# Four-sublayer trunk: convolution module, two feed-forward layers, gated delta network

A Trainium2 kernel in Tile, and a series of changes to it. Each change is traced through the code, then its result is given.

The kernel keeps the residual as sixteen [128, 256] tiles and runs a convolution module, a feed-forward layer, a delta network and a second feed-forward layer over it, each behind a norm. Weights arrive by DMA as `raw` tiles, and ScalarE and VectorE split them into `hi` and `lo` parts that TensorE multiplies with activations split the same way, accumulating in PSUM banks. In the convolution module, depthwise taps are shared among TensorE, ScalarE, VectorE and GpSimd, and a layer norm over channels feeds the `pw2` products, whose first five columns run together, with the first chunk of their weights prefetched. Every buffer is a tile with a tag and a fixed number of slots, and the semaphores are derived from tile accesses. `issue_after`, `high_priority` and `manual_schedule` only steer the order of issue.

## The inputs

The reference program's inputs, by name, type and shape:

~~~text
x: float32 [1, 256, 2048]
mix_norm: float32 [2, 2048]
ffn_norm: float32 [2, 2048]
final_norm: float32 [2048]
cv_w_pw1: float32 [1, 2048, 4096]
cv_b_pw1: float32 [1, 4096]
cv_w_dw: float32 [1, 31, 2048]
cv_b_dw: float32 [1, 2048]
cv_ln_g: float32 [1, 2048]
cv_ln_b: float32 [1, 2048]
cv_w_pw2: float32 [1, 2048, 2048]
cv_b_pw2: float32 [1, 2048]
dn_w_in: float32 [1, 2048, 12416]
dn_w_conv: float32 [1, 5, 8192]
dn_a_log: float32 [1, 2, 32]
dn_dt_bias: float32 [1, 2, 32]
dn_norm_w: float32 [1, 128]
dn_w_out: float32 [1, 4096, 2048]
ffn_w_gate_up: float32 [2, 2048, 11264]
ffn_w_down: float32 [2, 5632, 2048]
~~~

## The kernel

This version passes the check below. Parts that the changes do not touch are left out, as marked.

~~~python
from contextlib import ExitStack, nullcontext
import concourse.bass as bass
import concourse.tile as tile
from concourse import mybir
from concourse._compat import with_exitstack
F32 = mybir.dt.float32
F32R = mybir.dt.float32r
AF = mybir.ActivationFunctionType
ALU = mybir.AluOpType
AX = mybir.AxisListType
P = 128
S = 256
D = 2048
KD = D // P
FFN = 5632
KF = FFN // P
NKH = 16
NVH = 32
TAPS = 31
CK = 8
CS = 4
NEG = -1.0e30
PSB = {"lin": 3, "sum": 1, "a": 1, "b": 2, "g": 1}
HP = 550
OUT0 = 26
LAST = 2500
ORDER = "q0 zzz q1 zzzzzzzz q2 v0 q3 zzz v1 q4 v2 q5 zzz v3 q6 v4 q7 zzz v5 v6 zzzz v7 zzzzzzzz".split()
LAG = 6
STEP = 3
CHAIN = 1200
FIRST = 4
SHIFTED = 6
NPE = [5] * 12 + [6, 6, 6, 12]
NPOOL = [11] * 12 + [11, 11, 11, 6]
NDIAG = 16
WP = 800
RAW = 3
HI = 4
XB = 7
FIRSTS = 5
PRE = 5
FILL = 0
MORE = 2
PAR = {}
_n = 0
for _name, _w in (
    ("mixn", 2 * KD), ("ffnn", 2 * KD), ("finn", KD), ("bpw1", 2 * KD),
    ("bdw", KD), ("lng", KD), ("lnb", KD), ("bpw2", KD), ("wcv", 64 * 5), ("nw", 1),
    ("alog", 1), ("dtb", 1), ("wdw", KD * TAPS),
):
    PAR[_name] = _n
    _n += _w
NPAR = _n
CST = {}
NRES = PAR["wdw"]
_n = 0
for _name, _w in (
# ... lines 58 to 63 left out
NCST = _n
def fv(ap, off, *dims):
    return bass.AP(ap.tensor, ap.offset + off, [list(ap.ap[0]), *[list(d) for d in dims]])
class Trunk:
    def __init__(self, ctx, tc, x, par, cst, pw1, pw2, win, wout, gu, dn, out):
        self.ctx, self.tc, self.nc = ctx, tc, tc.nc
        self.x, self.par_d, self.cst_d, self.out = x, par, cst, out
        self.pw1, self.pw2, self.win, self.wout, self.gu, self.dn = pw1, pw2, win, wout, gu, dn
        nc = self.nc
        pool = lambda name, **kw: ctx.enter_context(tc.tile_pool(name=name, bufs=1, **kw))
        self.cp = pool("const")
        self.wp = pool("weights")
        self.sp = pool("small")
        self.xp = pool("acts")
        self.ps = pool("psum", space=bass.MemoryType.PSUM)
        self.uid = 0
        self.pending = None
        self.tasks = None
        self.ahead = self.more = None
        self.split_ahead = []
        self.more_raw, self.five = RAW, None
        self.turn = False
        self.parts, self.nsplit = None, 0
        self.cst = self.cp.tile([P, NCST], F32, name="cst_sb")
        self.par = self.cp.tile([P, NRES], F32, name="par_sb")
        self.dram = pool("scratch", space=bass.MemoryType.DRAM)
        self.h_d = self.dram.tile([P, KD, S], F32, name="h_d")
    def new_h(self):
        self.hs = ExitStack()
        hp = self.hs.enter_context(self.tc.tile_pool(name=self.nm("resid"), bufs=1))
        self.h = [hp.tile([P, S], F32, tag=f"h{k}", name=self.nm(f"h{k}")) for k in range(KD)]
    def load_h(self, src, a=0, b=KD):
        for k in range(a, b):
            self.nc.sync.dma_start(self.h[k], src[:, k, :])
    def load_first(self, srcs):
        nc = self.nc
# ... lines 100 to 112 left out
        self.ahead = [raws[: len(srcs)], raws[len(srcs) :]]
    def free_h(self):
        self.hs.close()
    def nm(self, base):
        self.uid += 1
        return f"{base}_{self.uid}"
    def c(self, name, i=0, n=None):
        w = n if n is not None else 1
        return self.cst[:, CST[name] + i : CST[name] + i + w]
    def mat(self, name):
        return self.cst[:, CST[name] : CST[name] + P]
    def p(self, name, i=0):
        return self.par[:, PAR[name] + i : PAR[name] + i + 1]
    def raw_tile(self):
        self.turn = not self.turn
        if self.five is not None:
            self.turn = self.five % 5 in (1, 3)
            self.five += 1
        pool = self.more if self.more is not None and self.turn else self.wp
        return pool.tile([P, CK * P], F32, tag="raw", bufs=self.more_raw if pool is self.more else RAW, name=self.nm("raw"))
    def raw_weights(self, src, k0, n):
        raw = self.raw_tile()
        self.raw_dma = self.nc.sync.dma_start(raw[:, : n * P], src[:, k0 * P : (k0 + n) * P])
        return raw
    def halves(self, raw, i, n, pool=None):
        nc = self.nc
        r = raw[:, i * P : (i + n) * P]
        self.nsplit += 1
        bufs = XB if pool else HI
        if self.parts is not None and self.nsplit % 3 == 0:
            pool, bufs = self.parts, MORE
        hi, lo = ((pool or self.wp).tile([P, CS * P], F32R, tag=t, bufs=bufs, name=self.nm(t))[:, : n * P] for t in ("hi", "lo"))
        with self.tc.high_priority(WP):
            nc.scalar.copy(hi, r)
            nc.vector.tensor_tensor(lo, r, hi.bitcast(F32), op=ALU.subtract)
        return [(hi[:, x * P : (x + 1) * P], lo[:, x * P : (x + 1) * P]) for x in range(n)]
    def products(self, srcs, kt, acts, wide=False, tags=("lin",), pool=None, order=None):
        nc = self.nc
        order = order or range(kt)
        accs = [self.ps.tile([P, 512], F32, tag=t, bufs=PSB[t], name=self.nm("acc")) for t in tags]
        for k0 in range(0, kt, CK):
            n = min(CK, kt - k0)
            raws = self.ahead.pop(0) if self.ahead else [self.raw_weights(s, k0, n) for s in srcs]
            for i in range(0, n, CS):
                m = min(CS, n - i)
                ws = [self.split_ahead.pop(0) if self.split_ahead else self.halves(r, i, m, pool) for r in raws]
                for x in range(k0 + i, k0 + i + m):
                    k = order[x]
                    a = acts[k]
                    first, last = x == 0, x == kt - 1
                    for acc, w in zip(accs, ws):
                        hi, lo = w[k - k0 - i]
                        if wide:
                            if not first:
                                nc.tensor.matmul(acc[:, S:], lo, a[:, :S], start=False, stop=False)
                            nc.tensor.matmul(acc, hi, a, start=first, stop=last)
                            if first:
                                nc.tensor.matmul(acc[:, S:], lo, a[:, :S], start=False, stop=False)
                        else:
                            nc.tensor.matmul(acc[:, :S], hi, a[:, :S], start=first, stop=False)
                            nc.tensor.matmul(acc[:, :S], hi, a[:, S:], start=False, stop=False)
                            nc.tensor.matmul(acc[:, :S], lo, a[:, :S], start=False, stop=last)
                if self.tasks is not None:
                    self.step()
        if self.pending is not None:
            with self.tc.high_priority(HP):
                self.rstd = self.pending()
            self.pending = None
        return [(acc[:, :S], acc[:, S:]) if wide else acc[:, :S] for acc in accs]
    def spawn(self, task):
        self.tasks.append([self.now, task])
    def step(self):
        self.now += 1
        for t in list(self.tasks):
            if t[0] <= self.now:
                with self.tc.high_priority(CHAIN):
                    n = next(t[1], None)
                if n is None:
                    self.tasks.remove(t)
                else:
                    t[0] = self.now + n
    def linear(self, src, kt, acts, wide=False):
        return self.products([src], kt, acts, wide)[0]
    def split(self, dst, src, eng=None):
        nc = self.nc
        nc.scalar.copy(dst[:, :S], src)
        (eng or nc.vector).tensor_tensor(dst[:, S:], src, dst[:, :S].bitcast(F32), op=ALU.subtract)
    def norm_begin(self):
        self.ss = self.sp.tile([P, S], F32, tag="ss", bufs=2, name=self.nm("ss"))
        self.ss_n = 0
        self.xs = [None] * KD
    def norm_tile(self, k, wname, wi, prep=True, first=None):
        nc = self.nc
        h = self.h[k]
        w = self.p(wname, wi + k)
        if prep:
            xs = self.xp.tile([P, 2 * S], F32R, tag=f"xs{k}", name=self.nm(f"xs{k}"))
            if first and k == 0:
                t = nc.scalar.activation(self.ss, h, AF.Square)
            with self.tc.issue_after(t.ins) if first and k == 0 else nullcontext():
                nc.scalar.activation(xs[:, :S], h, AF.Copy, scale=w)
            nc.vector.scalar_tensor_tensor(
                xs[:, S:], h, w, xs[:, :S].bitcast(F32), op0=ALU.mult, op1=ALU.subtract)
            self.xs[k] = xs
        sq = self.ss
        if self.ss_n:
            sq = (first or self.sp).tile([P, S], F32, tag="m" if first else "sq", bufs=4 if first else 1, name=self.nm("sq"))
        last = not prep and k == KD - 1
        if first:
            if k:
                nc.scalar.activation(sq, h, AF.Square)
        else:
            (nc.vector if last else nc.gpsimd).tensor_tensor(sq, h, h, op=ALU.mult)
        self.rest = sq if last else None
        if last:
            self.warm(AF.Sqrt, self.ss)
        elif self.ss_n:
            (nc.vector if first else nc.gpsimd).tensor_tensor(self.ss, self.ss, sq, op=ALU.add)
        self.ss_n += 1
    def token_sum(self, *ts):
        acc = self.ps.tile([P, S], F32, tag="sum", bufs=PSB["sum"], name=self.nm("tsum"))
        for n, t in enumerate(ts):
            self.nc.tensor.matmul(acc, self.mat("ones"), t, start=(n == 0), stop=(n == len(ts) - 1))
        return acc
    def warm(self, func, after):
        t = self.sp.tile([P, 1], F32, tag="warm", bufs=1, name=self.nm("warm"))
        self.nc.scalar.activation(t, after[:, :1], func)
    def rsqrt(self, src, scale, eps, then=None, out=None):
        nc = self.nc
        r = self.sp.tile([P, S], F32, tag="rstd", bufs=2, name=self.nm("rstd"))
        nc.scalar.activation(r, src, AF.Sqrt, scale=scale, bias=eps)
        if then is not None:
            self.warm(then, r)
        out = r if out is None else out
        nc.vector.reciprocal(out, r)
        return out
    def norm_end(self):
        ss = [self.ss] if self.rest is None else [self.ss, self.rest]
        self.pending = lambda: self.rsqrt(self.token_sum(*ss), 1.0 / D, self.c("eps6"))
    def conv_module(self, next_norm):
# ... lines 253 to 255 left out
        with tc.tile_pool(name="conv", bufs=1, reuse_waits="tile") as cv:
            self.norm_begin()
            with tc.high_priority(HP):
                for k in range(KD):
                    self.norm_tile(k, "mixn", 0, first=cv)
            self.norm_end()
            xs = self.xs
            new = lambda tag, bufs: cv.tile([P, S], F32, tag=tag, bufs=bufs, name=self.nm(tag))
            half = TAPS // 2
            wdw = cv.tile([P, KD * TAPS], F32, name="wdw")
            nc.sync.dma_start(wdw, self.par_d[:, NRES:])
            ups = []
            for i in range(4):
                up = cv.tile([P, S + 2 * half], F32, name=f"up{i}")
# ... lines 270 to 275 left out
            def add(key, t, n, last):
                if n == 0:
                    tag = "a" if key == "s1" else "sum"
                    sums[key] = self.ps.tile([P, S], F32, tag=tag, bufs=PSB[tag], name=self.nm(key))
                self.summed = nc.tensor.matmul(sums[key], self.mat("ones"), t, start=(n == 0), stop=last)
            def second(j):
                d = us[j]
                if j < SHIFTED:
                    nc.gpsimd.tensor_tensor(d, d, shift, op=ALU.subtract)
                if j >= FIRST:
                    add("s1", d, j - FIRST, j == KD - 1)
                sq = new("lsq", 2)
                self.sq_done = nc.scalar.activation(sq, d, AF.Square)
                add("s2", sq, j, j == KD - 1)
                ds.append(d)
            for j in range(KD):
                if j == 0:
                    pa, pg = self.products([self.pw1[j], self.pw1[KD + j]], KD, xs, tags=("lin", "lin"))
                else:
                    pa = self.linear(self.pw1[j], KD, xs)
                rstd = self.rstd
                ta, tg = new("ta", 2), new("tg", 2)
                up = ups[j % 4]
                u = up[:, half : half + S]
# ... lines 300 to 302 left out
                with tc.high_priority(LAST if j == KD - 1 else 0):
                    nc.vector.tensor_tensor(tg, pg, rstd, op=ALU.mult)
                    nc.scalar.activation(tg, tg, AF.Sigmoid, bias=self.p("bpw1", KD + j))
                    nc.vector.scalar_tensor_tensor(u, ta, self.p("bpw1", j), tg, op0=ALU.add, op1=ALU.mult)
                    w = lambda t: wdw[:, j * TAPS + t : j * TAPS + t + 1]
                    x = lambda t: up[:, t : t + S]
# ... lines 309 to 311 left out
                    if j == KD - 1:
                        own = self.ps.tile([P, S], F32, tag="b", bufs=PSB["b"], name=self.nm("own"))
                    diags = []
                    for t in range(2, 2 + npe):
                        g = cv.tile([P, P], F32, tag="diag", bufs=NDIAG, name=self.nm("diag"))
                        nc.scalar.activation(g, self.mat("ident"), AF.Copy, scale=w(t))
                        diags.append(g)
                    r = [self.ps.tile([P, S], F32, tag=g, bufs=PSB[g], name=self.nm("r")) for g in ("b", "g")]
                    for n, g in enumerate(diags):
                        nc.tensor.matmul(r[0], g, x(2 + n), start=(n == 0), stop=(n == npe - 1))
                    if j < SHIFTED:
                        nc.scalar.activation(r[1], x(1), AF.Copy, scale=w(1))
                    else:
                        nc.vector.scalar_tensor_tensor(r[1], x(1), w(1), shift, op0=ALU.mult, op1=ALU.subtract)
                    nc.scalar.activation(acc, x(0), AF.Identity, scale=w(0), bias=self.p("bdw", j))
                    for t in range(2 + npe, 2 + npe + npool):
                        m = new("m", 4)
                        scaled = nc.scalar.activation(m, x(t), AF.Copy, scale=w(t))
                        nc.gpsimd.tensor_tensor(acc, acc, m, op=ALU.add)
                    rs = (own, r[1]) if own else r
                    for n, t in enumerate(range(2 + npe + npool, TAPS)):
                        o = rs[n % 2]
                        if n == 0 and own:
                            nc.vector.tensor_scalar(o, x(t), w(t), None, op0=ALU.mult)
                        else:
                            nc.vector.scalar_tensor_tensor(o, x(t), w(t), o, op0=ALU.mult, op1=ALU.add)
                    if own:
                        self.more, self.five, self.more_raw = cv, 0, 2
                        with tc.issue_after(self.raw_dma.ins):
                            raws = [self.raw_weights(self.pw2[c], 0, CK) for c in range(FIRSTS)]
                        pre = [None] * FIRSTS
                        def highs(c):
                            r = raws[c][:, : CS * P]
                            hi, lo = (cv.tile([P, CS * P], F32R, tag=t, bufs=XB, name=self.nm(t)) for t in ("hi", "lo"))
                            nc.scalar.copy(hi, r)
                            pre[c] = (r, hi, lo)
                        def weights(c, after=None):
                            r, hi, lo = pre[c]
                            with tc.issue_after(after.ins) if after else nullcontext():
                                nc.vector.tensor_tensor(lo, r, hi.bitcast(F32), op=ALU.subtract)
                            pre[c] = [(hi[:, x * P : (x + 1) * P], lo[:, x * P : (x + 1) * P]) for x in range(CS)]
                        with tc.issue_after(scaled.ins):
                            self.warm(AF.Sqrt, tg)
                            for c in range(PRE):
                                highs(c)
                    if own:
                        part = new("part", 1)
                        nc.vector.tensor_copy(part, own)
                        for o in (r[1], r[0]):
                            nc.vector.tensor_tensor(part, o, part, op=ALU.add)
                        t = nc.vector.tensor_tensor(acc, acc, part, op=ALU.add)
                        weights(0, t)
                        weights(1, t)
                    else:
                        for o in r:
                            nc.vector.tensor_tensor(acc, acc, o, op=ALU.add)
                us.append(acc)
                if j < FIRST:
                    add("s1", acc, j, j == FIRST - 1)
                if j == FIRST - 1:
                    shift = new("shift", 1)
                    nc.scalar.activation(shift, sums["s1"], AF.Copy, scale=1.0 / (FIRST * P))
                    for i in range(FIRST):
                        second(i)
                elif j >= FIRST:
                    second(j)
            dm, dq, var = new("dm", 1), new("dq", 1), new("var", 1)
            lr, ml = (self.ps.tile([P, S], F32, tag="b", bufs=PSB["b"], name=self.nm("ln")) for _ in range(2))
            order = range(KD)
            ys = [cv.tile([P, 2 * S], F32R, tag=f"y{j}", name=self.nm("y")) for j in order]
            with tc.high_priority(HP), tc.manual_schedule(engines={mybir.EngineType.DVE, mybir.EngineType.Activation}):
                nc.vector.tensor_scalar(dm, sums["s1"], 1.0 / D, None, op0=ALU.mult)
                nc.scalar.activation(dq, sums["s1"], AF.Square, scale=1.0 / D)
                known = nc.vector.scalar_tensor_tensor(var, sums["s2"], 1.0 / D, dq, op0=ALU.mult, op1=ALU.subtract)
                rt = self.sp.tile([P, S], F32, tag="rstd", bufs=2, name=self.nm("rstd"))
                nc.scalar.activation(rt, var, AF.Sqrt, scale=1.0, bias=self.c("eps5"))
                self.warm(AF.Silu, rt)
                weights(2)
                nc.vector.reciprocal(lr, rt)
                nc.vector.tensor_tensor(ml, dm, lr, op=ALU.mult)
                mul = lambda n: n < KD and nc.vector.tensor_tensor(ds[n], ds[n], lr, op=ALU.mult)
                def sub(n):
                    if n < KD:
                        self.begun = nc.vector.tensor_tensor(ds[n], ds[n], ml, op=ALU.subtract)
                        nc.scalar.activation(ds[n], ds[n], AF.Silu, scale=self.p("lng", n), bias=self.p("lnb", n))
                        nc.scalar.copy(ys[n][:, :S], ds[n])
                def low(n):
                    nc.vector.tensor_tensor(ys[n][:, S:], ds[n], ys[n][:, :S].bitcast(F32), op=ALU.subtract)
                mul(0)
                sub(0)
                mul(1)
                sub(1)
                weights(3)
                low(0)
                mul(2)
                sub(2)
                weights(4)
                low(1)
                for n in range(2, KD):
                    mul(n + 1)
                    sub(n + 1)
                    low(n)
                    if n == 2:
                        begun = self.begun
            self.norm_begin()
            with tc.issue_after(begun.ins):
                self.ahead, self.split_ahead = [raws], pre[:PRE]
                first = self.products(self.pw2[:FIRSTS], KD, ys, wide=True, tags=("lin", "lin", "lin", "g", "a")[:FIRSTS], pool=cv, order=order)
            self.more, self.more_raw, self.five = None, RAW, None
            self.turn = False
            for j in range(KD):
                a0, a1 = first[j] if j < FIRSTS else self.linear(self.pw2[j], KD, ys, wide=True)
                nc.vector.scalar_tensor_tensor(
                    self.h[j], a0, self.p("bpw2", j), self.h[j], op0=ALU.add, op1=ALU.add)
                nc.vector.tensor_tensor(self.h[j], a1, self.h[j], op=ALU.add)
                self.norm_tile(j, *next_norm)
            self.norm_end()
    def ffn(self, layer, next_norm, prep=True, store=False):
        nc, tc, sp = self.nc, self.tc, self.sp
        xs = self.xs
        with tc.tile_pool(name=f"ffn{layer}", bufs=1, reuse_waits="tile") as fp:
            hid = []
            for j in range(KF):
                self.more = fp if j > 1 else None
                new = lambda tag: fp.tile([P, S], F32, tag=tag, bufs=2, name=self.nm(tag))
                g0, g1 = self.linear(self.gu[layer, j], KD, xs, wide=True)
                rstd = self.rstd
                tg, tu, hf = new("tg"), new("tu"), new("hf")
                nc.scalar.copy(tg, g1)
                nc.vector.tensor_tensor(tg, g0, tg, op=ALU.add)
                nc.vector.tensor_tensor(tg, tg, rstd, op=ALU.mult)
                nc.scalar.activation(tg, tg, AF.Silu)
                nc.gpsimd.tensor_tensor(tg, tg, rstd, op=ALU.mult)
                u0, u1 = self.linear(self.gu[layer, KF + j], KD, xs, wide=True)
                nc.scalar.copy(tu, u1)
                nc.vector.tensor_tensor(tu, u0, tu, op=ALU.add)
                nc.vector.tensor_tensor(hf, tu, tg, op=ALU.mult)
                hs = fp.tile([P, 2 * S], F32R, tag=f"hs{j}", name=self.nm("hs"))
                self.split(hs, hf)
                hid.append(hs)
            self.norm_begin()
            for j in range(KD):
                for acc in self.linear(self.dn[layer, j], KF, hid, wide=True):
                    nc.vector.tensor_tensor(self.h[j], acc, self.h[j], op=ALU.add)
                if store:
                    nc.sync.dma_start(self.h_d[:, j, :], self.h[j])
                self.norm_tile(j, *next_norm, prep=prep)
            self.more = None
            self.norm_end()
    def deltanet(self, next_norm):
# ... lines 462 to 464 left out
        self.c_d = dram.tile([NVH, 2 * S], F32, name="c_d")
        self.a_d = [dram.tile([P, 1024], F32, name=f"a_d{v}") for v in range(NVH)]
        self.z_d = [dram.tile([P, S], F32, name=f"z_d{v}") for v in range(NVH)]
        self.y_d = [dram.tile([P, S], F32, name=f"y_d{v}") for v in range(NVH)]
        G = NKH // 2
        with (tc.tile_pool(name="dn0", bufs=1, reuse_waits="tile") as d0,
              tc.tile_pool(name="dn1", bufs=1, reuse_waits="tile") as d1):
# ... lines 472 to 474 left out
            self.tasks, self.now = [], 0
            self.v, self.gated, self.inv, self.rt, self.heads_done = {}, 0, {}, {}, [False] * G
            xd = {}
            for what in ORDER:
# ... lines 479 to 494 left out
        with (tc.tile_pool(name="out0", bufs=1, reuse_waits="tile") as o0,
              tc.tile_pool(name="out1", bufs=1, reuse_waits="tile") as o1):
            ys = []
            for v in range(NVH):
                y = o0.tile([P, S], F32, tag="y", bufs=4, name=self.nm("y"))
                nc.sync.dma_start(y, self.y_d[v])
                t = (o0 if v < OUT0 else o1).tile([P, 2 * S], F32R, tag=f"ys{v}", name=self.nm("ys"))
                self.split(t, y)
                ys.append(t)
            self.norm_begin()
            first = self.products(self.wout[:3], NVH, ys, wide=True, tags=("lin", "lin", "lin"))
            for j in range(KD):
                for acc in first[j] if j < 3 else self.linear(self.wout[j], NVH, ys, wide=True):
                    nc.vector.tensor_tensor(self.h[j], acc, self.h[j], op=ALU.add)
                self.norm_tile(j, *next_norm)
            self.norm_end()
    DN = {
# ... lines 512 to 518 left out
    EARLY = {"stk", "tri", "z32", "z64", "bl", "xd", "w0", "pd", "F", "cb", "e", "am", "kk", "kq", "qk", "rs", "sq"}
    def d(self, tag, rows=P):
        n, bufs = self.DN[tag]
        pool = self.d0 if tag in self.EARLY else self.d1
        return pool.tile([rows, n], F32, tag=tag, bufs=bufs, name=self.nm(tag))
    def pst(self, tag, rows=P):
        n, bufs = S if tag in ("b", "sum") else 4 * P, PSB[tag]
        return self.ps.tile([rows, n], F32, tag=tag, bufs=bufs, name=self.nm("ps" + tag))
    def dn_setup(self):
        nc = self.nc
        self.filled = False
        self.S, self.T = self.d("stk"), self.d("tri")
        self.z32, self.z64, self.bl, self.pb = self.d("z32"), self.d("z64"), self.d("bl"), [self.d("pb"), self.d("pb")]
# ... lines 532 to 540 left out
    def dn_gates(self):
        nc = self.nc
        V = nc.vector
# ... lines 544 to 561 left out
        for b in range(2):
            nc.tensor.transpose(tp[:, b * P : (b + 1) * P], m[:, b * P : (b + 1) * P], self.mat("ident"))
        gt = self.d("v")
        nc.scalar.copy(gt, tp)
# ... lines 566 to 568 left out
        for d in range(2):
            c0 = 64 + 32 * d
            for b in range(2):
                nc.tensor.matmul(ct[:, 64 * d + 32 * b : 64 * d + 32 * b + 32], mats[d], gt[:, b, c0 : c0 + 32],
                                 start=True, stop=True)
            nc.tensor.matmul(ct[:, 128 + 32 * d : 160 + 32 * d], self.mat("lt" if d else "gt"),
                             gt[:, d, c0 : c0 + 32], start=True, stop=True)
        self.dg = self.d("dg").rearrange("p (d b v) -> p d b v", d=2, b=2)
        self.cr = self.d("cr").rearrange("p (d v) -> p d v", d=2)
# ... lines 578 to 583 left out
        for d in range(2):
            for b in range(2):
                nc.tensor.matmul(cf[:, (2 * d + b) * P : (2 * d + b + 1) * P], gt[:, b, 64 + 32 * d : 96 + 32 * d],
                                 mats[d], start=True, stop=True)
        cs = self.d("cb", 32)
        nc.scalar.copy(cs, cf)
        nc.sync.dma_start(self.c_d, cs)
    def short_conv(self, n):
# ... lines 592 to 597 left out
        for i in (0, 1, 3, 4):
            s = i - 2
            lo, hi = max(0, -s), S - max(0, s)
            nc.vector.scalar_tensor_tensor(
                u[:, lo:hi], t[:, lo + s : hi + s], w(i), u[:, lo:hi], op0=ALU.mult, op1=ALU.add)
        return self.silu2(u, "s2" if n >= 2 * NKH else "qk")
    def silu2(self, u, tag):
        nc = self.nc
        th, s2 = self.d("th"), self.d(tag)
        nc.scalar.activation(th, u, AF.Tanh, scale=0.5)
        nc.vector.scalar_tensor_tensor(s2, th, 1.0, u, op0=ALU.add, op1=ALU.mult)
        return s2
    def dn_qk(self, g, xd):
        nc = self.nc
        act, sqs = [], []
        self.spawn(self.dn_norm(g, act, sqs, xd))
        for r in range(4):
            s2 = self.short_conv((r % 2) * NKH + 2 * g + r // 2)
            sq = self.d("sq")
            nc.scalar.activation(sq, s2, AF.Square)
            act.append(s2)
            sqs.append((self.now, sq))
    def dn_norm(self, g, act, sqs, xd):
        nc = self.nc
        ss = None
        for r in range(4):
            while len(sqs) <= r or self.now < sqs[r][0] + LAG:
                yield 1
            if r == 0:
                ss = self.pst("sum")
            nc.tensor.matmul(ss[:4], self.c("sel", 4 * r, 4), sqs[r][1], start=(r == 0), stop=(r == 3))
        rs = self.d("rs", 4)
        nc.scalar.copy(rs, ss[:4])
        yield STEP
        tp = self.pst("sum")
        for b in range(2):
            nc.tensor.transpose(tp[:, 4 * b : 4 * b + 4], rs[:, b * P : (b + 1) * P], self.mat("ident")[:4, :4])
        rt = self.d("rt")
        nc.vector.tensor_scalar(rt[:, :8], tp[:, :8], 4e-6, None, op0=ALU.add)
# ... lines 637 to 651 left out
    def dn_front(self, g, qk, xds):
        nc = self.nc
        xd = xds[g] = self.d("xd")
        for h in range(2):
            q, k = qk[2 * h], qk[2 * h + 1]
            grams = []
            for x, tag in ((k, "kk"), (q, "kq")):
                ga = self.pst("g")
                for i, (a, b) in enumerate(((0, 1), (0, 0), (1, 1), (1, 0))):
                    nc.tensor.matmul(ga[:, i * P : (i + 1) * P], k[:, a * P : (a + 1) * P], x[:, b * P : (b + 1) * P],
                                     start=True, stop=True)
                gs = self.d(tag)
                for a in range(2):
# ... lines 665 to 693 left out
    def dn_fill(self, x, xd):
        while self.filled:
            yield 1
        self.filled = x == 1
        for q in range(4):
            pr = slice(32 * q, 32 * q + 32)
            for d in range(2):
                blocks = fv(xd[pr], d * 8 * P + 32 * q, (2 * P, 4), (P, 2), (1, 32))
                self.nc.scalar.activation(fv(self.S[pr], 32 * (16 * x + 2 * d), (128, 4), (32, 2), (1, 32)), blocks, AF.Copy, scale=-1.0)
            yield 1
    def dn_lanes(self, inv):
        nc = self.nc
        V, S, T = nc.vector, self.S, self.T
# ... lines 707 to 709 left out
        def turned(dst, src):
            for a in range(0, 32, 8):
                nc.scalar.activation(nt(dst, a, 8), tr(src, a, 8), AF.Copy, scale=bm)
# ... lines 713 to 719 left out
        R = S
        V.tensor_copy(fv(T, at(0, 1), (66, 16)), fv(L, at(0, 1), (66, 16)))
        F = self.d("F")
# ... lines 723 to 733 left out
        for s in (4, 8, 16):
            for p in range(16 // s):
                b = 2 * s * p
                F = self.d("F")
# ... lines 738 to 760 left out
        V.transpose(tr(tt), tr(tm))
        self.filled = False
        inv += [tt, tb]
    def dn_inverse(self, x, xd, tt, tb):
        nc = self.nc
        V, A = nc.vector, nc.scalar
# ... lines 767 to 783 left out
        def each(lhs, rhs, n, es=range(8)):
            o = self.pst("a")
            for m, e in enumerate(es):
                nc.tensor.matmul(o[:, m * n : (m + 1) * n], lhs[:, e * P : (e + 1) * P], rhs(e), start=True, stop=True)
            return o
        yield 0
        o = each(z32, lambda e: both(tt, e), 64)
# ... lines 791 to 812 left out
    def dn_heads(self, g):
        nc = self.nc
        blk = lambda t, m: t[:, m * P : (m + 1) * P]
        while g not in self.inv or (g and not self.heads_done[g - 1]) or any(4 * g + i not in self.v for i in range(4)):
            yield 1
        pb, rt = self.inv.pop(g), self.rt.pop(g)
        ot, os = [None] * 4, self.d("os")
        def two(terms):
            o = self.pst("b")
            for b, (l, r) in enumerate(terms):
                nc.tensor.matmul(blk(o, b), l, r, start=True, stop=True)
            return o
        def head(i):
            v = self.v.pop(4 * g + i)
# ... lines 827 to 839 left out
            for b, terms in ((0, ((1, fa), (3, ba), (5, bb))), (1, ((0, fa), (2, fb), (4, bb)))):
                for n, (l, r) in enumerate(terms):
                    nc.tensor.matmul(blk(o, b), blk(ar, l), r, start=(n == 0), stop=(n == 2))
            t = self.d("ot")
            nc.scalar.copy(t, o[:, :S])
# ... lines 845 to 848 left out
        for h in range(2):
            for _ in zip(head(2 * h), head(2 * h + 1)):
                yield STEP
        self.heads_done[g] = True
        osv, rq = fv(os, 0, (4, 2), (2, 2), (1, 2)), fv(rt, 8, (2, 2), (0, 2), (4, 2))
        nc.vector.tensor_tensor(osv, osv, rq, op=ALU.mult)
# ... lines 855 to 862 left out
        for i in range(4):
# ... lines 864 to 866 left out
            for b in range(2):
                nc.tensor.transpose(blk(tp, b), blk(ot[i], b), self.mat("ident"))
            on = self.d("on")
            nc.scalar.activation(on, tp, AF.Copy, scale=self.nwh)
# ... lines 871 to 875 left out
    def dn_v(self, n):
        self.spawn(self.dn_turn(n, self.short_conv(2 * NKH + n), self.now + LAG))
    def dn_turn(self, n, s2, at):
        nc = self.nc
        while self.now < at or n // 4 not in self.rt:
            yield 1
        tp = self.pst("g")
        for b in range(2):
            nc.tensor.transpose(tp[:, b * P : (b + 1) * P], s2[:, b * P : (b + 1) * P], self.mat("ident"))
        v, rt = self.d("v"), self.rt[n // 4]
        for b in range(2):
# ... lines 887 to 890 left out
    def dn_gate(self, n):
        nc = self.nc
        acc = self.linear(self.win[64 + n], KD, self.xs)
        z = self.d("t")
        nc.vector.tensor_tensor(z, acc, self.rstd, op=ALU.mult)
        nc.sync.dma_start(self.z_d[n], self.silu2(z, "s2"))
    def finish(self):
# ... lines 898 to 900 left out
        own = self.ps.tile([P, S], F32, tag="b", bufs=PSB["b"], name=self.nm("own"))
        ss = [self.ss, self.rest]
        self.rsqrt(self.token_sum(*ss), 1.0 / D, self.c("eps6"), None, own)
        rstd = self.sp.tile([P, S], F32, tag="rstd", bufs=2, name=self.nm("rstd"))
# ... lines 905 to 914 left out
def trunk_kernel(ctx: ExitStack, tc: tile.TileContext, x, par, cst, pw1, pw2, win, wout, gu, dn, out):
    t = Trunk(ctx, tc, x, par, cst, pw1, pw2, win, wout, gu, dn, out)
    t.conv_module(("ffnn", 0))
    t.ffn(0, ("mixn", KD), store=True)
    t.deltanet(("ffnn", KD))
    t.ffn(1, ("finn", 0), prep=False)
    t.finish()
def constants():
# ... lines 923 to 940 left out
    put("sel", np.tile(np.eye(4, dtype=np.float32).reshape(1, 16), (P, 1)))
    put("mhalf", np.full((P, 1), -0.5, np.float32))
    put("eps6", np.full((P, 1), 1e-6, np.float32))
    put("eps5", np.full((P, 1), 1e-5, np.float32))
    return c
def layout(i):
    import numpy as np
# ... lines 948 to 959 left out
    blk = lambda w: np.ascontiguousarray(
        w.reshape(w.shape[0] // P, P, w.shape[1] // P, P).transpose(2, 1, 0, 3)).reshape(w.shape[1] // P, P, -1)
    return {
        "x": np.ascontiguousarray(f["x"][0].T.reshape(KD, P, S).transpose(1, 0, 2)),
        "par": np.ascontiguousarray(np.concatenate(parts, axis=1)),
# ... lines 965 to 972 left out
def kernel(**inputs):
# ... lines 974 to 978 left out
    args = [
        nc.dram_tensor(f"in_{n}", a.shape, mybir.dt.from_np(a.dtype), kind="ExternalInput").ap()
        for n, a in arrays.items()
    ]
    args.append(nc.dram_tensor("out_0", (P, KD, S), F32, kind="ExternalOutput").ap())
# ... lines 984 to 989 left out
~~~

## The check

Each version is built for the chip and then run in the instruction-level simulator with its race detector on. The run must end, and the outputs must be finite and agree with the reference within bounds. A version can fail by a data race (a PSUM bank conflict among them), a semaphore race, a deadlock, NaN or inf, wrong values, a read of memory that it has not written, or a refusal by the build. The simulator fills memory that was never written with NaN and refuses most reads of bytes that still belong to an earlier tile. Tile gives a tile its slot at its first write; tiles of one tag take their slots in the order in which the code first writes them, while other ready work may be reordered; a deadlock over slots is found when the kernel is built.

## Change 1, to the kernel above

~~~diff
--- before.py
+++ after.py
@@ -81,7 +81,7 @@
         self.tasks = None
         self.ahead = self.more = None
         self.split_ahead = []
-        self.more_raw, self.five = RAW, None
+        self.more_raw = RAW
         self.turn = False
         self.parts, self.nsplit = None, 0
         self.cst = self.cp.tile([P, NCST], F32, name="cst_sb")
@@ -125,9 +125,6 @@
         return self.par[:, PAR[name] + i : PAR[name] + i + 1]
     def raw_tile(self):
         self.turn = not self.turn
-        if self.five is not None:
-            self.turn = self.five % 5 in (1, 3)
-            self.five += 1
         pool = self.more if self.more is not None and self.turn else self.wp
         return pool.tile([P, CK * P], F32, tag="raw", bufs=self.more_raw if pool is self.more else RAW, name=self.nm("raw"))
     def raw_weights(self, src, k0, n):
@@ -336,7 +333,7 @@
                         else:
                             nc.vector.scalar_tensor_tensor(o, x(t), w(t), o, op0=ALU.mult, op1=ALU.add)
                     if own:
-                        self.more, self.five, self.more_raw = cv, 0, 2
+                        self.more, self.turn, self.more_raw = cv, True, 2
                         with tc.issue_after(self.raw_dma.ins):
                             raws = [self.raw_weights(self.pw2[c], 0, CK) for c in range(FIRSTS)]
                         pre = [None] * FIRSTS
@@ -351,7 +348,7 @@
                                 nc.vector.tensor_tensor(lo, r, hi.bitcast(F32), op=ALU.subtract)
                             pre[c] = [(hi[:, x * P : (x + 1) * P], lo[:, x * P : (x + 1) * P]) for x in range(CS)]
                         with tc.issue_after(scaled.ins):
-                            self.warm(AF.Sqrt, tg)
+                            self.warm(AF.Sqrt, m)
                             for c in range(PRE):
                                 highs(c)
                     if own:
@@ -386,7 +383,6 @@
                 rt = self.sp.tile([P, S], F32, tag="rstd", bufs=2, name=self.nm("rstd"))
                 nc.scalar.activation(rt, var, AF.Sqrt, scale=1.0, bias=self.c("eps5"))
                 self.warm(AF.Silu, rt)
-                weights(2)
                 nc.vector.reciprocal(lr, rt)
                 nc.vector.tensor_tensor(ml, dm, lr, op=ALU.mult)
                 mul = lambda n: n < KD and nc.vector.tensor_tensor(ds[n], ds[n], lr, op=ALU.mult)
@@ -399,25 +395,22 @@
                     nc.vector.tensor_tensor(ys[n][:, S:], ds[n], ys[n][:, :S].bitcast(F32), op=ALU.subtract)
                 mul(0)
                 sub(0)
+                weights(3)
                 mul(1)
+                low(0)
                 sub(1)
-                weights(3)
-                low(0)
-                mul(2)
-                sub(2)
                 weights(4)
-                low(1)
-                for n in range(2, KD):
+                begun = self.begun
+                for n in range(1, KD):
                     mul(n + 1)
+                    low(n)
                     sub(n + 1)
-                    low(n)
-                    if n == 2:
-                        begun = self.begun
             self.norm_begin()
+            weights(2, known)
             with tc.issue_after(begun.ins):
                 self.ahead, self.split_ahead = [raws], pre[:PRE]
                 first = self.products(self.pw2[:FIRSTS], KD, ys, wide=True, tags=("lin", "lin", "lin", "g", "a")[:FIRSTS], pool=cv, order=order)
-            self.more, self.more_raw, self.five = None, RAW, None
+            self.more, self.more_raw = None, RAW
             self.turn = False
             for j in range(KD):
                 a0, a1 = first[j] if j < FIRSTS else self.linear(self.pw2[j], KD, ys, wide=True)
~~~

The change drops the `five` counter so that `raw_tile` alternates pools from `turn`, reads `m` instead of `tg` in the warm-up, and reorders the vector work around the layer norm. Two things are to be checked: whether the `raw` tiles of each group of five get slots in `cv` and `wp` without a circular wait, and whether `weights(2, known)` writes its `lo` before the matmuls that read it.

`self.turn` is set to True and toggled by each call, so the first five `raw` tiles go to `wp`, `cv`, `wp`, `cv`, `wp`. The sixth call toggles to True, and the group for `k0` = 8 goes to `cv`, `wp`, `cv`, `wp`, `cv`: three tiles on the two `cv` slots. Columns 0 and 2 hold both, and each is last read by its `halves` call with `i` = 4. Column 4's DMA waits for that release. The `hi` tiles of `i` = 4 come after column 4's `hi` of `i` = 0 in their tag, and that copy waits for column 4's DMA. The circle is closed.

`weights(2, known)` is traced before `products` and replaces `pre[2]` before `pre[:PRE]` is taken, so the matmuls are ordered behind its `lo`.

`self.warm(AF.Sqrt, m)` takes the root of a signed product. The deadlock over slots is found in the build, before any value is computed.

Verdict: it deadlocks.

Result: the version deadlocked.

~~~text
DeadlockException: Deadlock detected!
Tile raw_826_3971 (needed by I-3972, InstDMACopy from kernel.py::132) is waiting for a slot of tag 'raw' of pool 'conv' (bufs=2); all of that tag's slots are held by raw_822_3963, raw_824_3967.
Tile acc_856_4131 (needed by I-4138, InstMatmult from kernel.py::165) is waiting for a slot of tag 'lin' of pool 'psum' (bufs=3); all of that tag's slots are held by acc_807_3858, acc_808_3859, acc_809_3860.
Tile raw_875_4219 (needed by I-4220, InstDMACopy from kernel.py::132) is waiting for a slot of tag 'raw' of pool 'weights' (bufs=3); all of that tag's slots are held by raw_823_3965, raw_825_3969, raw_870_4193.
[cut]
~~~

## Change 2, to the kernel above

This one passes the check and is taken as given; a later change starts from it.

~~~diff
--- before.py
+++ after.py
@@ -39,7 +39,7 @@
 XB = 7
 FIRSTS = 5
 PRE = 5
-FILL = 0
+FILL = 26
 MORE = 2
 PAR = {}
 _n = 0
~~~

## Change 3, to the kernel above

~~~diff
--- before.py
+++ after.py
@@ -386,7 +386,6 @@
                 rt = self.sp.tile([P, S], F32, tag="rstd", bufs=2, name=self.nm("rstd"))
                 nc.scalar.activation(rt, var, AF.Sqrt, scale=1.0, bias=self.c("eps5"))
                 self.warm(AF.Silu, rt)
-                weights(2)
                 nc.vector.reciprocal(lr, rt)
                 nc.vector.tensor_tensor(ml, dm, lr, op=ALU.mult)
                 mul = lambda n: n < KD and nc.vector.tensor_tensor(ds[n], ds[n], lr, op=ALU.mult)
@@ -399,21 +398,18 @@
                     nc.vector.tensor_tensor(ys[n][:, S:], ds[n], ys[n][:, :S].bitcast(F32), op=ALU.subtract)
                 mul(0)
                 sub(0)
+                weights(3)
                 mul(1)
+                low(0)
                 sub(1)
-                weights(3)
-                low(0)
-                mul(2)
-                sub(2)
                 weights(4)
-                low(1)
-                for n in range(2, KD):
+                begun = self.begun
+                for n in range(1, KD):
                     mul(n + 1)
+                    low(n)
                     sub(n + 1)
-                    low(n)
-                    if n == 2:
-                        begun = self.begun
             self.norm_begin()
+            weights(2, known)
             with tc.issue_after(begun.ins):
                 self.ahead, self.split_ahead = [raws], pre[:PRE]
                 first = self.products(self.pw2[:FIRSTS], KD, ys, wide=True, tags=("lin", "lin", "lin", "g", "a")[:FIRSTS], pool=cv, order=order)
~~~

The change moves `weights(2)` out of the manually scheduled block to follow `known`, places `weights(3)` and `weights(4)` earlier, and reorders the `mul`, `sub` and `low` calls. Two things are to be checked: whether every `ds[n]` and `ys[n]` still gets its steps once and in dependency order, and whether the `lo` tiles, now written 0, 1, 3, 4, 2, get slots without a circular wait.

The order is `mul(0)`, `sub(0)`, `weights(3)`, `mul(1)`, `low(0)`, `sub(1)`, `weights(4)`, then for `n` = 1 to 15 `mul(n + 1)`, `low(n)`, `sub(n + 1)`. The calls with 16 fall to `n < KD`, so each step covers 0 to 15 once. From index 2 up, `mul(n)` and `sub(n)` stand in iteration `n - 1` and `low(n)` in the next. Multiply, shift, Silu, `hi` copy and remainder are therefore traced in dependency order, and the tile accesses order them across VectorE and ScalarE.

The `lo` tag of `cv` has `XB` = 7 slots, and the five early tiles are its first users, so 0, 1, 3, 4, 2 all find a free slot. `weights(2, known)` needs `raws[2]`, its `hi` and `known`, and it replaces `pre[2]` before `pre[:PRE]` is taken. In the next half-chunk two `lo` tiles take the free slots. The other three wait for matmuls on `ys[0]` to `ys[3]`, whose inputs need nothing from `products`, so no circle forms.

Verdict: it passes the check.

Result: the version passed the check.

## Change 4, on top of change 3

~~~diff
--- before.py
+++ after.py
@@ -39,7 +39,7 @@
 XB = 7
 FIRSTS = 5
 PRE = 5
-FILL = 0
+FILL = 26
 MORE = 2
 PAR = {}
 _n = 0
@@ -81,7 +81,7 @@
         self.tasks = None
         self.ahead = self.more = None
         self.split_ahead = []
-        self.more_raw, self.five = RAW, None
+        self.more_raw = RAW
         self.turn = False
         self.parts, self.nsplit = None, 0
         self.cst = self.cp.tile([P, NCST], F32, name="cst_sb")
@@ -125,9 +125,6 @@
         return self.par[:, PAR[name] + i : PAR[name] + i + 1]
     def raw_tile(self):
         self.turn = not self.turn
-        if self.five is not None:
-            self.turn = self.five % 5 in (1, 3)
-            self.five += 1
         pool = self.more if self.more is not None and self.turn else self.wp
         return pool.tile([P, CK * P], F32, tag="raw", bufs=self.more_raw if pool is self.more else RAW, name=self.nm("raw"))
     def raw_weights(self, src, k0, n):
@@ -336,7 +333,7 @@
                         else:
                             nc.vector.scalar_tensor_tensor(o, x(t), w(t), o, op0=ALU.mult, op1=ALU.add)
                     if own:
-                        self.more, self.five, self.more_raw = cv, 0, 2
+                        self.more, self.turn, self.more_raw = cv, True, 2
                         with tc.issue_after(self.raw_dma.ins):
                             raws = [self.raw_weights(self.pw2[c], 0, CK) for c in range(FIRSTS)]
                         pre = [None] * FIRSTS
@@ -345,15 +342,16 @@
                             hi, lo = (cv.tile([P, CS * P], F32R, tag=t, bufs=XB, name=self.nm(t)) for t in ("hi", "lo"))
                             nc.scalar.copy(hi, r)
                             pre[c] = (r, hi, lo)
+                            return hi
                         def weights(c, after=None):
                             r, hi, lo = pre[c]
                             with tc.issue_after(after.ins) if after else nullcontext():
                                 nc.vector.tensor_tensor(lo, r, hi.bitcast(F32), op=ALU.subtract)
                             pre[c] = [(hi[:, x * P : (x + 1) * P], lo[:, x * P : (x + 1) * P]) for x in range(CS)]
                         with tc.issue_after(scaled.ins):
-                            self.warm(AF.Sqrt, tg)
+                            self.warm(AF.Sqrt, m)
                             for c in range(PRE):
-                                highs(c)
+                                pre_hi = highs(c)
                     if own:
                         part = new("part", 1)
                         nc.vector.tensor_copy(part, own)
@@ -375,6 +373,10 @@
                         second(i)
                 elif j >= FIRST:
                     second(j)
+            idle = self.ps.tile([P, 512], F32, tag="lin", bufs=PSB["lin"], name=self.nm("idle"))
+            with tc.issue_after(self.summed.ins):
+                for n in range(FILL):
+                    nc.tensor.matmul(idle, pre_hi[:, :P], pre_hi, start=True, stop=True)
             dm, dq, var = new("dm", 1), new("dq", 1), new("var", 1)
             lr, ml = (self.ps.tile([P, S], F32, tag="b", bufs=PSB["b"], name=self.nm("ln")) for _ in range(2))
             order = range(KD)
@@ -413,7 +415,7 @@
             with tc.issue_after(begun.ins):
                 self.ahead, self.split_ahead = [raws], pre[:PRE]
                 first = self.products(self.pw2[:FIRSTS], KD, ys, wide=True, tags=("lin", "lin", "lin", "g", "a")[:FIRSTS], pool=cv, order=order)
-            self.more, self.more_raw, self.five = None, RAW, None
+            self.more, self.more_raw = None, RAW
             self.turn = False
             for j in range(KD):
                 a0, a1 = first[j] if j < FIRSTS else self.linear(self.pw2[j], KD, ys, wide=True)
~~~

The change adds 26 `idle` matmuls on `pre_hi` after the last sum, replaces the `five` counter with plain alternation of `turn`, and warms from `m`. Two things are to be checked: whether the `idle` tile takes and gives back a `lin` slot without blocking the accumulators in `products`, and whether the `raw` tiles of both groups of five fit the slots of `cv` and `wp` in their write order.

`idle` is one [P, 512] F32 tile of tag `lin`, which has three slots. Its only accesses are the 26 matmuls, which read `pre_hi`, follow `self.summed` and need nothing from `products`. Its slot returns after the last of them, so the three `lin` accumulators of `products` are not blocked by it.

With `turn` set to True and toggled by every call, the prefetched five use `wp`, `cv`, `wp`, `cv`, `wp`, which fits three and two slots. Five is odd, so the next group, at `k0` = 8, begins on `cv` and puts columns 0, 2 and 4 there. Columns 0 and 2 fill both slots until `halves` reads them with `i` = 4. Those `hi` tiles come, within their tag, after column 4's `hi` of `i` = 0. That one needs column 4's DMA, and the DMA needs a slot from column 0 or 2: a deadlock.

`self.warm(AF.Sqrt, m)` takes the root of a signed product. The slot circle stops the build.

Verdict: it deadlocks.

Result: the version deadlocked.

~~~text
DeadlockException: Deadlock detected!
Tile raw_827_3998 (needed by I-3999, InstDMACopy from kernel.py::132) is waiting for a slot of tag 'raw' of pool 'conv' (bufs=2); all of that tag's slots are held by raw_823_3990, raw_825_3994.
Tile acc_857_4158 (needed by I-4165, InstMatmult from kernel.py::165) is waiting for a slot of tag 'lin' of pool 'psum' (bufs=3); all of that tag's slots are held by acc_808_3885, acc_809_3886, acc_810_3887.
Tile raw_876_4246 (needed by I-4247, InstDMACopy from kernel.py::132) is waiting for a slot of tag 'raw' of pool 'weights' (bufs=3); all of that tag's slots are held by raw_824_3992, raw_826_3996, raw_871_4220.
[cut]
~~~

## Change 5, on top of change 3

~~~diff
--- before.py
+++ after.py
@@ -39,7 +39,7 @@
 XB = 7
 FIRSTS = 5
 PRE = 5
-FILL = 0
+FILL = 26
 MORE = 2
 PAR = {}
 _n = 0
@@ -81,7 +81,7 @@
         self.tasks = None
         self.ahead = self.more = None
         self.split_ahead = []
-        self.more_raw, self.five = RAW, None
+        self.more_raw = RAW
         self.turn = False
         self.parts, self.nsplit = None, 0
         self.cst = self.cp.tile([P, NCST], F32, name="cst_sb")
@@ -125,9 +125,6 @@
         return self.par[:, PAR[name] + i : PAR[name] + i + 1]
     def raw_tile(self):
         self.turn = not self.turn
-        if self.five is not None:
-            self.turn = self.five % 5 in (1, 3)
-            self.five += 1
         pool = self.more if self.more is not None and self.turn else self.wp
         return pool.tile([P, CK * P], F32, tag="raw", bufs=self.more_raw if pool is self.more else RAW, name=self.nm("raw"))
     def raw_weights(self, src, k0, n):
@@ -336,7 +333,7 @@
                         else:
                             nc.vector.scalar_tensor_tensor(o, x(t), w(t), o, op0=ALU.mult, op1=ALU.add)
                     if own:
-                        self.more, self.five, self.more_raw = cv, 0, 2
+                        self.more, self.turn, self.more_raw = cv, True, 2
                         with tc.issue_after(self.raw_dma.ins):
                             raws = [self.raw_weights(self.pw2[c], 0, CK) for c in range(FIRSTS)]
                         pre = [None] * FIRSTS
@@ -345,15 +342,16 @@
                             hi, lo = (cv.tile([P, CS * P], F32R, tag=t, bufs=XB, name=self.nm(t)) for t in ("hi", "lo"))
                             nc.scalar.copy(hi, r)
                             pre[c] = (r, hi, lo)
+                            return hi
                         def weights(c, after=None):
                             r, hi, lo = pre[c]
                             with tc.issue_after(after.ins) if after else nullcontext():
                                 nc.vector.tensor_tensor(lo, r, hi.bitcast(F32), op=ALU.subtract)
                             pre[c] = [(hi[:, x * P : (x + 1) * P], lo[:, x * P : (x + 1) * P]) for x in range(CS)]
                         with tc.issue_after(scaled.ins):
-                            self.warm(AF.Sqrt, tg)
+                            self.warm(AF.Sqrt, m)
                             for c in range(PRE):
-                                highs(c)
+                                pre_hi = highs(c)
                     if own:
                         part = new("part", 1)
                         nc.vector.tensor_copy(part, own)
@@ -375,6 +373,10 @@
                         second(i)
                 elif j >= FIRST:
                     second(j)
+            idle = self.ps.tile([P, 512], F32, tag="lin", bufs=PSB["lin"], name=self.nm("idle"))
+            with tc.issue_after(self.summed.ins):
+                for n in range(FILL):
+                    nc.tensor.matmul(idle, pre_hi[:, :P], pre_hi, start=True, stop=True)
             dm, dq, var = new("dm", 1), new("dq", 1), new("var", 1)
             lr, ml = (self.ps.tile([P, S], F32, tag="b", bufs=PSB["b"], name=self.nm("ln")) for _ in range(2))
             order = range(KD)
@@ -408,12 +410,11 @@
                     mul(n + 1)
                     low(n)
                     sub(n + 1)
-            self.norm_begin()
             weights(2, known)
             with tc.issue_after(begun.ins):
                 self.ahead, self.split_ahead = [raws], pre[:PRE]
                 first = self.products(self.pw2[:FIRSTS], KD, ys, wide=True, tags=("lin", "lin", "lin", "g", "a")[:FIRSTS], pool=cv, order=order)
-            self.more, self.more_raw, self.five = None, RAW, None
+            self.more, self.more_raw = None, RAW
             self.turn = False
             for j in range(KD):
                 a0, a1 = first[j] if j < FIRSTS else self.linear(self.pw2[j], KD, ys, wide=True)
~~~

The change adds 26 `idle` matmuls, replaces the `five` counter with plain alternation of `turn`, warms from `m`, and removes the `norm_begin` call before the `pw2` products. Two things are to be checked: whether `self.ss` and `ss_n` hold a fresh start when `norm_tile` runs on the new `h`, and whether the `raw` tiles of both groups of five get `cv` and `wp` slots without a circular wait.

`norm_begin` makes a new `ss` tile and sets `ss_n` to 0. The sixteen `norm_tile` calls of the first norm leave `ss_n` at 16. Without the second call, `norm_tile` at `j` = 0 adds its `sq` to the old `self.ss`, so the sum holds the squares of the input as well as those of the new `h`, and the `rstd` used by `ffn` is wrong. This is a fault of values.

The toggled `turn` gives the first five `raw` tiles `wp`, `cv`, `wp`, `cv`, `wp`, and the five at `k0` = 8 `cv`, `wp`, `cv`, `wp`, `cv`. Two `cv` slots go to columns 0 and 2, and column 4 waits. Columns 0 and 2 are released only after `halves` with `i` = 4, whose `hi` tiles follow column 4's `hi` of `i` = 0 in the tag. That copy waits for column 4's data, so nothing moves. The build finds this deadlock before any value is computed.

Verdict: it deadlocks.

Result: the version deadlocked.

~~~text
DeadlockException: Deadlock detected!
Tile raw_826_3997 (needed by I-3998, InstDMACopy from kernel.py::132) is waiting for a slot of tag 'raw' of pool 'conv' (bufs=2); all of that tag's slots are held by raw_822_3989, raw_824_3993.
Tile acc_857_4159 (needed by I-4166, InstMatmult from kernel.py::165) is waiting for a slot of tag 'lin' of pool 'psum' (bufs=3); all of that tag's slots are held by acc_807_3884, acc_808_3885, acc_809_3886.
Tile raw_876_4247 (needed by I-4248, InstDMACopy from kernel.py::132) is waiting for a slot of tag 'raw' of pool 'weights' (bufs=3); all of that tag's slots are held by raw_823_3991, raw_825_3995, raw_871_4221.
[cut]
~~~

## Change 6, on top of change 2

~~~diff
--- before.py
+++ after.py
@@ -126,7 +126,7 @@
     def raw_tile(self):
         self.turn = not self.turn
         if self.five is not None:
-            self.turn = self.five % 5 in (1, 3)
+            self.turn = self.five % FIRSTS in (1, 3)
             self.five += 1
         pool = self.more if self.more is not None and self.turn else self.wp
         return pool.tile([P, CK * P], F32, tag="raw", bufs=self.more_raw if pool is self.more else RAW, name=self.nm("raw"))
@@ -345,6 +345,7 @@
                             hi, lo = (cv.tile([P, CS * P], F32R, tag=t, bufs=XB, name=self.nm(t)) for t in ("hi", "lo"))
                             nc.scalar.copy(hi, r)
                             pre[c] = (r, hi, lo)
+                            return hi
                         def weights(c, after=None):
                             r, hi, lo = pre[c]
                             with tc.issue_after(after.ins) if after else nullcontext():
@@ -353,7 +354,7 @@
                         with tc.issue_after(scaled.ins):
                             self.warm(AF.Sqrt, tg)
                             for c in range(PRE):
-                                highs(c)
+                                pre_hi = highs(c)
                     if own:
                         part = new("part", 1)
                         nc.vector.tensor_copy(part, own)
@@ -375,6 +376,10 @@
                         second(i)
                 elif j >= FIRST:
                     second(j)
+            idle = self.ps.tile([P, 512], F32, tag="lin", bufs=PSB["lin"], name=self.nm("idle"))
+            with tc.issue_after(self.summed.ins):
+                for n in range(FILL):
+                    nc.tensor.matmul(idle, pre_hi[:, :P], pre_hi, start=True, stop=True)
             dm, dq, var = new("dm", 1), new("dq", 1), new("var", 1)
             lr, ml = (self.ps.tile([P, S], F32, tag="b", bufs=PSB["b"], name=self.nm("ln")) for _ in range(2))
             order = range(KD)
@@ -400,31 +405,30 @@
                 mul(0)
                 sub(0)
                 mul(1)
+                weights(3)
                 sub(1)
-                weights(3)
-                low(0)
                 mul(2)
-                sub(2)
-                weights(4)
-                low(1)
-                for n in range(2, KD):
-                    mul(n + 1)
-                    sub(n + 1)
+                for n in range(KD):
                     low(n)
-                    if n == 2:
+                    if n == 1:
+                        for c in range(4, PRE):
+                            weights(c)
+                    sub(n + 2)
+                    mul(n + 3)
+                    if n == 1:
                         begun = self.begun
             self.norm_begin()
             with tc.issue_after(begun.ins):
                 self.ahead, self.split_ahead = [raws], pre[:PRE]
                 first = self.products(self.pw2[:FIRSTS], KD, ys, wide=True, tags=("lin", "lin", "lin", "g", "a")[:FIRSTS], pool=cv, order=order)
-            self.more, self.more_raw, self.five = None, RAW, None
-            self.turn = False
+            self.five = None
             for j in range(KD):
                 a0, a1 = first[j] if j < FIRSTS else self.linear(self.pw2[j], KD, ys, wide=True)
                 nc.vector.scalar_tensor_tensor(
                     self.h[j], a0, self.p("bpw2", j), self.h[j], op0=ALU.add, op1=ALU.add)
                 nc.vector.tensor_tensor(self.h[j], a1, self.h[j], op=ALU.add)
                 self.norm_tile(j, *next_norm)
+            self.more, self.more_raw, self.turn = None, RAW, False
             self.norm_end()
     def ffn(self, layer, next_norm, prep=True, store=False):
         nc, tc, sp = self.nc, self.tc, self.sp
~~~

The change adds 26 `idle` matmuls on `pre_hi`, rearranges the `mul`, `sub`, `low` and `weights` calls, and keeps `self.more` on `cv` through the remaining `pw2` columns. Two things are to be checked: whether each `ds[n]` is multiplied, shifted and split in order for every `n`, and whether the `raw` tiles alternating between `cv` and `wp` in the later `linear` calls get slots without a circular wait.

`mul` runs for 0, 1 and 2 before the loop and `n + 3` in it, `sub` for 0 and 1 and then `n + 2`, and `low` for `n`. The tests against `KD` drop the excess, so each covers 0 to 15 once. From index 3 up, `mul` stands in iteration `n - 3`, `sub` in `n - 2`, `low` in `n`; indices 0 to 2 keep the same sequence. `weights` still covers 0 to 4 before `pre[:PRE]` is taken.

`five % FIRSTS` puts each group of five on three `wp` and two `cv` slots, exactly `RAW` and `more_raw`. The tenth call leaves `turn` False, so each later `linear` takes `cv` at `k0` = 0 and `wp` at `k0` = 8. With one source, a tile's two `halves` calls precede the next `raw` tile, so every slot wait looks back to earlier lines. `self.more` becomes None while `cv` is still open.

`idle` fills one bank and is touched only by its 26 matmuls, so its `lin` slot returns to `products`.

Verdict: it passes the check.

Result: the version passed the check.
